# A change to a kernel

A Trainium2 kernel in Tile for eight cores. Each change is traced through the code before it is run; then its result is given, and at the end why.

## The reference

~~~python
import jax, jax.numpy as jnp
from jax import lax
import numpy as np
D_MODEL = 1024
BATCH = 1
SEQ = 256
DEPTH = 1
CHUNK = 64
N_META = 16
POOL_WIDTH = 512
POOL_WINDOWS = (2, 4, 8, 16)
POOL_GROUPS = len(POOL_WINDOWS)
POOL_GROUP_DIM = POOL_WIDTH // POOL_GROUPS
POOL_OUT_DIM = D_MODEL // POOL_GROUPS
CONV_WIDTH = 512
CONV_KERNEL = 31
N_BRANCHES = 2
IN_COLS = POOL_WIDTH + 2 * CONV_WIDTH + N_BRANCHES * D_MODEL
N_EXPERTS = 32
TOP_K = 4
D_EXPERT = D_MODEL
SWIGLU_LIMIT = 7.0
SWIGLU_ALPHA = 1.702
MOE_BLOCK = 256
RMS_EPS = 1e-5
LN_EPS = 1e-5
kernel_name = "hybrid_pool_conformerconv_moe_block"
def rmsnorm(x, g):
    xf = x.astype(jnp.float32)
    y = xf * lax.rsqrt(jnp.mean(xf * xf, axis=-1, keepdims=True) + RMS_EPS)
    return (y * g.astype(jnp.float32)).astype(x.dtype)
def pool_mixer(u, w_grp, scale):
    b, l, _ = u.shape
    uf = u.astype(jnp.float32)
    cs = jnp.cumsum(uf, axis=1)
    t = jnp.arange(1, l + 1, dtype=jnp.float32)[None, :, None]
    outs = []
    for g, w in enumerate(POOL_WINDOWS):
        c = cs[..., g * POOL_GROUP_DIM:(g + 1) * POOL_GROUP_DIM]
        c_prev = jnp.pad(c, ((0, 0), (w, 0), (0, 0)))[:, :l]
        mean = (c - c_prev) / jnp.minimum(t, float(w))
        outs.append(mean - uf[..., g * POOL_GROUP_DIM:(g + 1) * POOL_GROUP_DIM])
    d = jnp.stack(outs, axis=2).astype(u.dtype)
    y = jnp.einsum('blgc,gcd->blgd', d, w_grp).reshape(b, l, D_MODEL)
    return y * scale
def conformer_conv(v, gt, k_dw, b_dw, ln_g, ln_b, w_pw2, b_pw2):
    a = v * jax.nn.sigmoid(gt)
    c = lax.conv_general_dilated(
        a, k_dw[:, None, :], window_strides=(1,),
        padding=[(CONV_KERNEL - 1, 0)],
        dimension_numbers=('NWC', 'WIO', 'NWC'),
        feature_group_count=CONV_WIDTH) + b_dw
    cf = c.astype(jnp.float32)
    mu = jnp.mean(cf, axis=-1, keepdims=True)
    var = jnp.mean(jnp.square(cf - mu), axis=-1, keepdims=True)
    cn = ((cf - mu) * lax.rsqrt(var + LN_EPS) * ln_g.astype(jnp.float32)
          + ln_b.astype(jnp.float32)).astype(v.dtype)
    return jax.nn.silu(cn) @ w_pw2 + b_pw2
def moe_ffn(h, router_w, router_b, w_gu, b_gu, w_dn, b_dn):
    n_tok = h.shape[0]
    logits = h.astype(jnp.float32) @ router_w.astype(jnp.float32) + router_b.astype(jnp.float32)
    top_v, top_i = lax.top_k(logits, TOP_K)
    gates = jax.nn.softmax(top_v, axis=-1)
    n_assign = n_tok * TOP_K
    e_flat = top_i.reshape(-1)
    tok_flat = jnp.arange(n_assign, dtype=jnp.int32) // TOP_K
    g_flat = gates.reshape(-1)
    order = jnp.argsort(e_flat)
    se, stok, sg = e_flat[order], tok_flat[order], g_flat[order]
    counts = jnp.bincount(e_flat, length=N_EXPERTS)
    padded = (counts + MOE_BLOCK - 1) // MOE_BLOCK * MOE_BLOCK
    start = jnp.cumsum(counts) - counts
    pend = jnp.cumsum(padded)
    pstart = pend - padded
    dest = pstart[se] + jnp.arange(n_assign, dtype=jnp.int32) - start[se]
    n_blocks = -(-n_assign // MOE_BLOCK) + N_EXPERTS
    n_slots = n_blocks * MOE_BLOCK
    slot_tok = jnp.zeros((n_slots,), jnp.int32).at[dest].set(stok)
    slot_g = jnp.zeros((n_slots,), jnp.float32).at[dest].set(sg)
    block_e = jnp.minimum(
        jnp.searchsorted(pend, jnp.arange(n_blocks, dtype=pend.dtype) * MOE_BLOCK, side='right'),
        N_EXPERTS - 1)
    def expert_block(args):
        idx, gw, e = args
        xb = h[idx]
        gu = xb @ w_gu[e] + b_gu[e]
        gate, up = gu[:, :D_EXPERT], gu[:, D_EXPERT:]
        gate = jnp.minimum(gate, SWIGLU_LIMIT)
        up = jnp.clip(up, -SWIGLU_LIMIT, SWIGLU_LIMIT)
        act = (up + 1.0) * (gate * jax.nn.sigmoid(gate * SWIGLU_ALPHA))
        y = act @ w_dn[e] + b_dn[e]
        return y * gw[:, None].astype(y.dtype)
    y = lax.map(expert_block, (slot_tok.reshape(n_blocks, MOE_BLOCK),
                               slot_g.reshape(n_blocks, MOE_BLOCK), block_e))
    return jax.ops.segment_sum(y.reshape(n_slots, D_MODEL), slot_tok, num_segments=n_tok)
def setup_float32(seed: int = 0) -> dict:
    key = jax.random.key(0)
    ks = jax.random.split(key, 24)
    f32 = jnp.float32
    n = lambda k, s, sc: jax.random.normal(k, s, f32) * sc
    L_ = DEPTH
    return {
        "x": n(ks[0], (BATCH, SEQ, D_MODEL), 1.0),
        "meta_tokens": n(ks[1], (N_META, D_MODEL), 1.0),
        "norm_mix_g": 1.0 + n(ks[2], (L_, D_MODEL), 0.05),
        "w_in": n(ks[3], (L_, D_MODEL, IN_COLS), D_MODEL ** -0.5),
        "b_in": n(ks[4], (L_, IN_COLS), 0.02),
        "w_pool_grp": n(ks[5], (L_, POOL_GROUPS, POOL_GROUP_DIM, POOL_OUT_DIM), POOL_GROUP_DIM ** -0.5),
        "pool_scale": 1.0 + n(ks[6], (L_, D_MODEL), 0.1),
        "w_dwconv": n(ks[7], (L_, CONV_KERNEL, CONV_WIDTH), CONV_KERNEL ** -0.5),
        "b_dwconv": n(ks[8], (L_, CONV_WIDTH), 0.02),
        "conv_ln_g": 1.0 + n(ks[9], (L_, CONV_WIDTH), 0.05),
        "conv_ln_b": n(ks[10], (L_, CONV_WIDTH), 0.02),
        "w_pw2": n(ks[11], (L_, CONV_WIDTH, D_MODEL), CONV_WIDTH ** -0.5),
        "b_pw2": n(ks[12], (L_, D_MODEL), 0.02),
        "w_out": n(ks[13], (L_, D_MODEL, D_MODEL), D_MODEL ** -0.5),
        "norm_ffn_g": 1.0 + n(ks[14], (L_, D_MODEL), 0.05),
        "router_w": n(ks[15], (L_, D_MODEL, N_EXPERTS), D_MODEL ** -0.5),
        "router_b": n(ks[16], (L_, N_EXPERTS), 0.01),
        "w_gate_up": n(ks[17], (L_, N_EXPERTS, D_MODEL, 2 * D_EXPERT), D_MODEL ** -0.5),
        "b_gate_up": n(ks[18], (L_, N_EXPERTS, 2 * D_EXPERT), 0.02),
        "w_down": n(ks[19], (L_, N_EXPERTS, D_EXPERT, D_MODEL), D_EXPERT ** -0.5),
        "b_down": n(ks[20], (L_, N_EXPERTS, D_MODEL), 0.02),
        "norm_final_g": 1.0 + n(ks[21], (D_MODEL,), 0.05),
    }
def reference_float32(x, meta_tokens, norm_mix_g, w_in, b_in, w_pool_grp, pool_scale,
              w_dwconv, b_dwconv, conv_ln_g, conv_ln_b, w_pw2, b_pw2, w_out,
              norm_ffn_g, router_w, router_b, w_gate_up, b_gate_up, w_down, b_down,
              norm_final_g):
    bsz, seq, d = x.shape
    meta = jnp.broadcast_to(meta_tokens[None].astype(x.dtype), (bsz, N_META, d))
    h = jnp.concatenate([meta, x], axis=1)
    length = seq + N_META
    c0 = POOL_WIDTH
    c1 = c0 + CONV_WIDTH
    c2 = c1 + CONV_WIDTH
    c3 = c2 + D_MODEL
    for l in range(DEPTH):
        xn = rmsnorm(h, norm_mix_g[l])
        proj = xn @ w_in[l] + b_in[l]
        u = proj[..., :c0]
        v = proj[..., c0:c1]
        gt = proj[..., c1:c2]
        g_a = proj[..., c2:c3]
        g_b = proj[..., c3:]
        y_a = pool_mixer(u, w_pool_grp[l], pool_scale[l])
        y_b = conformer_conv(v, gt, w_dwconv[l], b_dwconv[l], conv_ln_g[l], conv_ln_b[l],
                             w_pw2[l], b_pw2[l])
        mixed = jax.nn.sigmoid(g_a) * y_a + jax.nn.sigmoid(g_b) * y_b
        h = h + mixed @ w_out[l]
        hn = rmsnorm(h, norm_ffn_g[l]).reshape(bsz * length, d)
        h = h + moe_ffn(hn, router_w[l], router_b[l], w_gate_up[l], b_gate_up[l],
                        w_down[l], b_down[l]).reshape(bsz, length, d)
    h = rmsnorm(h, norm_final_g)
    return h[:, N_META:]
_drawn_inputs = setup_float32
def setup_float32(seed=0):
    import zlib
    import numpy as np
    out = dict(_drawn_inputs(seed))
    spreads = {}
    factors = {'b_gate_up': 5.768, 'b_down': 6.568}
    for name, (base, spread) in spreads.items():
        noise = np.random.default_rng([zlib.crc32(name.encode()), seed]).standard_normal(out[name].shape)
        drawn = base * np.exp(spread * noise) if base else spread * noise
        out[name] = __import__('jax').numpy.asarray(drawn.astype(out[name].dtype))
    for name, factor in factors.items():
        out[name] = (out[name] * factor).astype(out[name].dtype)
    return out
def setup_inputs():
    return {k: jnp.asarray(v).astype(jnp.bfloat16) for k, v in setup_float32(0).items()}
def reference(**inputs):
    out = reference_float32(**{k: v.astype(jnp.float32) for k, v in inputs.items()})
    return jax.tree.map(lambda v: v.astype(jnp.bfloat16), out)
~~~

## The kernel

This version passes the check below. Parts that the changes do not touch are left out, as marked.

~~~python
import concourse.bass as bass
from concourse import mybir
BF = mybir.dt.bfloat16
F32 = mybir.dt.float32
HF = mybir.dt.float16
ALU = mybir.AluOpType
ACT = mybir.ActivationFunctionType
AX = mybir.AxisListType
C8 = ("core_a", "core_b", "hbm")
RG = [list(range(8))]
D = 1024
NM = 16
L = 272
NE = 4
CAP = 64
EPS = 1e-5
def input_shard_spec():
    return {
        "w_pool_grp": (None, ("core_a", "core_b"), None, "hbm"),
        "pool_scale": (None, C8),
        "w_dwconv": (None, None, C8),
        "b_dwconv": (None, C8),
# ... lines 23 to 30 left out
def kernel(tc, ins, outs):
    nc = tc.nc
    out = outs[0]
    def sync_dep(later, earlier, why):
        tc.add_manual_dep(
            later.ins, earlier.ins.name,
            mybir.DependencyInfo(mybir.DependencyClass.Sync, mybir.DependencyReason.DATA),
            reason=why)
    def after(later, earlier):
        tc.add_manual_dep(
            later.ins, earlier.ins.name,
            mybir.DependencyInfo(mybir.DependencyClass.NoSync, mybir.DependencyReason.DATA),
            reason="issue order")
    import contextlib
    with contextlib.ExitStack() as st:
        cst = st.enter_context(tc.tile_pool(name="cst", bufs=1))
        wp = st.enter_context(tc.tile_pool(name="wp", bufs=2))
        wpc = st.enter_context(tc.tile_pool(name="wpc", bufs=1))
        est = contextlib.ExitStack()
        sb = est.enter_context(tc.tile_pool(name="sb", bufs=1))
        c_all = cst.tile([128, 8, 128], HF, name="c_all")
        recv1 = cst.tile([128, 2048], HF, name="recv1")
        hn_all = cst.tile([128, 8, 256], HF, name="hn_all")
        g_all = cst.tile([128, 2, 32], F32, name="g_all")
        recv2 = cst.tile([128, 2048], HF, name="recv2")
        o_all = cst.tile([128, 8, 130], F32, name="o_all")
        ones = cst.tile([128, 128], BF, name="ones")
        nc.vector.memset(ones[:], 1.0)
        ident = cst.tile([128, 128], BF, name="ident")
        nc.gpsimd.affine_select(ident[:], ones[:], pattern=[[-1, 128]], base=0, channel_multiplier=1,
                                compare_op=ALU.is_equal, fill=0.0)
        identh = cst.tile([128, 128], HF, name="identh")
        nc.vector.tensor_copy(identh[:], ident[:])
        tri = cst.tile([128, 128], BF, name="tri")
        nc.gpsimd.affine_select(tri[:], ones[:], pattern=[[1, 128]], base=0, channel_multiplier=-1,
                                compare_op=ALU.is_gt, fill=0.0)
        iota1 = cst.tile([128, CAP], F32, name="iota1")
        nc.gpsimd.iota(iota1[:], pattern=[[1, CAP]], base=1, channel_multiplier=0,
                       allow_small_or_imprecise_dtypes=True)
        nhalf = cst.tile([128, 4], F32, name="nhalf")
        nc.vector.memset(nhalf[:], -0.5)
        eps1 = cst.tile([128, 1], F32, name="eps1")
        nc.vector.memset(eps1[:], EPS)
        warm = cst.tile([128, 4], F32, name="warm")
# ... lines 75 to 78 left out
        prev = []
        def paced(n, **kw):
            i_ = nc.sync.dma_start(**kw)
            if len(prev) >= 3:
                sync_dep(i_, prev[-3], "pace")
            prev.extend([i_] * n)
        def load_gu(e, pool, ks=range(8), pairs=0):
            if len(gu_t) == e:
                gu_t.append([])
            for k in ks:
                if k % 2 == 0:
                    t_ = pool.tile([128, 2, 2048], BF, name=f"gu{k}", tag=f"gu{k}")
                    gu_t[e] += [t_[:, 0], t_[:, 1]]
                    if k < pairs:
                        paced(2, out=t_[:], in_=wgu[0, e, k * 128:(k + 2) * 128, :].rearrange("(a p) n -> p a n", p=128))
                if k >= pairs:
                    paced(1, out=gu_t[e][k], in_=wgu[0, e, k * 128:(k + 1) * 128, :])
        def load_dn(e, pool, pairs=False):
            d_l = []
            if pairs:
                for k in range(2):
                    t_ = pool.tile([128, 2, 2, 1024], BF, name=f"dnp{k}", tag=f"dnp{k}")
# ... lines 101 to 105 left out
            for k in range(4):
                t_ = pool.tile([128, 2048], BF, name=f"dn{k}", tag=f"dn{k}")
# ... lines 108 to 117 left out
        xt = [sb.tile([128, D], BF, name=f"x{i}") for i in range(2)]
        xm = sb.tile([NM, D], BF, name="xm", tag="xm")
        w_in = sb.tile([128, 8, 512], BF, name="w_in")
        wi = ins["w_in"][0].rearrange("(k p) n -> p k n", p=128)
        rows = sb.tile([64, 128], BF, name="rows")
        b5 = sb.tile([1, 512], BF, name="b5")
# ... lines 124 to 147 left out
        bdw = sb.tile([1, 64], BF, name="bdw")
        nc.gpsimd.dma_start(out=bdw[:], in_=ins["b_dwconv"][:, :])
        w_pool = sb.tile([128, 128], BF, name="w_pool")
# ... lines 151 to 156 left out
        sel = cst.tile([128, 2, 32], HF, name="sel")
# ... lines 158 to 162 left out
        identf = cst.tile([128, 128], F32, name="identf")
        nc.vector.tensor_copy(identf[:], ident[:])
        m4 = cst.tile([128, 128], F32, name="m4")
        id32 = cst.tile([128, 32], F32, name="id32")
# ... lines 167 to 169 left out
        ident2 = cst.tile([128, 64], BF, name="ident2")
        nc.vector.tensor_tensor(ident2[:], ident[:, 0:64], ident[:, 64:128], op=ALU.add)
        ptab = cst.tile([128, 8, 4], F32, name="ptab")
# ... lines 173 to 175 left out
        pcoef = cst.tile([128, 4], F32, name="pcoef")
        vpid = nc.vector.partition_id()
        selx = cst.tile([128, 2, 32], BF, name="selx")
# ... lines 179 to 182 left out
        with tc.collective(replica_groups=RG, shared_outs=[c_all[:], recv1[:], hn_all[:], g_all[:], recv2[:], o_all[:]],
                           sems=9) as cc:
            s_c, s_r1, s_hn, s_g, s_f0, s_f2, s_f3, s_o, s_o3 = cc.sems
            with tc.psum_pool(name="psA", bufs=8) as pp:
                def bank(dt=F32):
                    n = 512 if dt == F32 else 1024
                    return pp.tile([128, n], dt, name="bank", tag="bank")
                pr_ps = bank(BF)
                nc.tensor.transpose(pr_ps[:, 0:64], rows[:], ident[0:64, 0:64])
                cols = cst.tile([128, 64], F32, name="cols")
# ... lines 193 to 195 left out
                onel = sb.tile([1, L], BF, name="onel")
                nc.vector.memset(onel[:], 1.0)
                ss = sb.tile([128, 3], F32, name="ss")
                nc.vector.memset(ss[:], 1.0)
                junk = sb.tile([128, D], BF, name="junk", tag="tA0")
                junk2 = sb.tile([128, D], BF, name="junk2", tag="tA1")
# ... lines 202 to 204 left out
                junk3 = sb.tile([NM, D], BF, name="junk3", tag="tC")
                nc.scalar.activation(junk3[:], xm[:], ACT.Square, accum_out=ss[0:NM, 2:3])
                rs = sb.tile([128, 3], F32, name="rs")
                nc.vector.tensor_scalar(rs[:], ss[:], 1.0 / D, EPS, op0=ALU.mult, op1=ALU.add)
                pow_i = nc.gpsimd.tensor_tensor(rs[:], rs[:], nhalf[:, 0:3], op=ALU.pow)
                wdiag = sb.tile([128, 16, 64], BF, name="wdiag")
# ... lines 211 to 213 left out
                after(wd_i, pow_i)
                def pool_dma(**kw):
                    after(nc.gpsimd.dma_start(**kw), wd_i)
                w_pw2 = sb.tile([128, 4, 128], BF, name="w_pw2")
                pool_dma(out=w_pw2[:], in_=ins["w_pw2"][0].rearrange("(p k) n -> p k n", k=4))
                lnr = sb.tile([1, 1024], BF, name="lnr")
                gfr = sb.tile([1, 1024], BF, name="gfr", tag="xm")
# ... lines 221 to 223 left out
                w_out = sb.tile([128, D], BF, name="w_out")
                pool_dma(out=w_out[:], in_=ins["w_out"][0])
                rw = sb.tile([128, 8, 32], BF, name="rw")
                pool_dma(out=rw[:], in_=ins["router_w"][0].rearrange("(p k) n -> p k n", k=8))
                rb = sb.tile([1, 32], BF, name="rb")
                pool_dma(out=rb[:], in_=ins["router_b"][:, :])
                bgu = cst.tile([9, NE, 2, 128], BF, name="bgu")
# ... lines 231 to 233 left out
                bdn = cst.tile([NE, D], BF, name="bdn")
                pool_dma(out=bdn[:], in_=ins["b_down"][0])
                gfin = sb.tile([4, 256], BF, name="gfin")
                pool_dma(out=gfin[:], in_=ins["norm_final_g"].rearrange("(q f) -> q f", q=4))
                e8 = cst.tile([9, 8, 64], BF, name="e8")
# ... lines 239 to 241 left out
                q4 = cst.tile([4, 4, 32], BF, name="q4")
# ... lines 243 to 246 left out
                xs = [sb.tile([128, D], HF, name=f"xs{i}", tag=f"tA{i}") for i in range(2)]
                xsm = sb.tile([NM, D], HF, name="xsm", tag="tC")
# ... lines 249 to 251 left out
                xT = sb.tile([128, 8, L], HF, name="xT", tag="tD")
                for k in range(8):
# ... lines 254 to 260 left out
                    else:
                        nc.vector.tensor_scalar(xT[:, k, :], tp[:, 0:L], g_mix(k), None, op0=ALU.mult)
                def proj(c0, t0):
                    ps = bank()
                    nc.tensor.matmul(ps[:, 0:L - t0], b5[:, c0:c0 + 128], onel[:, t0:L], start=True, stop=False)
                    for k in range(8):
                        nc.tensor.matmul(ps[:, 0:L - t0], w_in[:, k, c0:c0 + 128], xT[:, k, t0:L],
                                         start=False, stop=k == 7)
                    return ps
                ps_vg = proj(128, 0)
                a2 = sb.tile([128, 288], HF, name="a2")
                nc.vector.memset(a2[:], 0.0)
                sg = sb.tile([128, L], F32, name="sg", tag="sg")
                nc.scalar.activation(sg[0:64, :], ps_vg[64:128, 0:L], ACT.Sigmoid)
                nc.vector.tensor_tensor(a2[0:64, 14:14 + L], ps_vg[0:64, 0:L], sg[0:64, :], op=ALU.mult)
                nc.scalar.copy(a2[64:128, 13:13 + L], a2[0:64, 14:14 + L])
                ps_u = proj(0, 0)
                c_ps = bank()
                for t in range(2):
                    o_ = c_ps[:, t * 64:(t + 1) * 64]
                    nc.tensor.matmul(o_, ones[0:1, :], bdw[:], start=True, stop=False)
                    for pr in range(16):
                        k0 = 2 * pr + t * 128
                        nc.tensor.matmul(o_, a2[:, k0:k0 + 128], wdiag[:, pr, :], start=False, stop=pr == 15)
                c_sb = sb.tile([128, 128], HF, name="c_sb")
                nc.scalar.copy(c_sb[:], c_ps[:, 0:128])
                inc = cc.remote_dma_broadcast_einops(c_all[:], c_sb[:], remote_sem=s_c, repeat="R p f -> S p R f")
                cc.wait_inc(s_c, inc, acquire=[c_all[:]])
                rw32 = sb.tile([128, 8, 32], F32, name="rw32")
# ... lines 290 to 292 left out
                sga = sb.tile([128, 256], F32, name="sga")
                sgb = sb.tile([128, 256], F32, name="sgb")
                nc.scalar.activation(sga[:], ps_ga[:, 0:256], ACT.Sigmoid)
                nc.scalar.activation(sgb[:], ps_gb[:, 0:256], ACT.Sigmoid)
                u = sb.tile([128, L], F32, name="u", tag="u")
                nc.vector.tensor_copy(u[:], ps_u[:, 0:L])
                win = [u]
                for i, w in enumerate((1, 2, 4, 8)):
                    s_ = sb.tile([128, L], F32, name=f"win{i}", tag="win", bufs=3)
                    lo = 2 * w - 1
                    nc.vector.tensor_tensor(s_[:, lo:L], win[-1][:, lo:L], win[-1][:, lo - w:L - w], op=ALU.add)
                    win.append(s_)
                dacc = u
                for g in range(4):
                    n_ = sb.tile([128, 256], HF if g == 3 else F32, name=f"dacc{g}", tag="dacc", bufs=2)
                    nc.vector.scalar_tensor_tensor(out=n_[:], in0=win[g + 1][:, NM:L], scalar=pcoef[:, g:g + 1],
                                                   in1=u[:, NM:L] if g == 0 else dacc[:], op0=ALU.mult,
                                                   op1=ALU.subtract if g == 0 else ALU.add)
                    dacc = n_
                ya_ps = bank()
                nc.tensor.matmul(ya_ps[:, 0:256], w_pool[:], dacc[:], start=True, stop=True)
                m1 = sb.tile([128, 256], F32, name="m1")
                nc.vector.scalar_tensor_tensor(out=m1[:], in0=ya_ps[:, 0:256], scalar=cols[:, 16:17], in1=sga[:],
                                               op0=ALU.mult, op1=ALU.mult)
                ln_ps = bank()
                for k in range(16):
                    src = lnr[:, 0:512] if k < 4 else lnr[:, 512:1024] if k < 8 else gfr[:]
                    m = 4 if k < 8 else 8
                    nc.tensor.matmul(ln_ps[:, k:k + 1], src.rearrange("o (c k) -> o k c", k=m)[:, k % m, :], ones[0:1, 0:1],
                                     start=True, stop=True, skip_group_check=True)
                lnf = sb.tile([128, 16], F32, name="lnf")
                nc.scalar.copy(lnf[:], ln_ps[:, 0:16])
                st6 = sb.tile([128, 2, 6], F32, name="st6")
                mv = sb.tile([128, 2, 2], F32, name="mv")
                cn = sb.tile([128, 2, 512], HF, name="cn", tag="tA0")
                lrs = sb.tile([128, 2], F32, name="lrs")
                cview = c_all[:].rearrange("p r (t c) -> p t r c", t=2)
                ccop = sb.tile([128, 2, 512], HF, name="ccop", tag="tA1")
# ... lines 331 to 336 left out
                for t in range(2):
                    nc.vector.tensor_scalar(cn[:, t, :], ccop[:, t, :], mv[:, t, 0:1], lrs[:, t:t + 1],
                                            op0=ALU.subtract, op1=ALU.mult)
                sl = sb.tile([128, 4, 256], HF, name="sl", tag="tC")
                yb_ps = bank()
                for k in range(4):
                    tp = bank(HF)
                    for t in range(2):
                        nc.tensor.transpose(tp[:, t * 128:(t + 1) * 128], cn[:, t, :].rearrange("p (c k) -> p k c", k=4)[:, k, :], identh[:])
                    nc.scalar.activation(sl[:, k, :], tp[:, 0:256], ACT.Silu, scale=lnf[:, k:k + 1], bias=lnf[:, 4 + k:5 + k])
                    nc.tensor.matmul(yb_ps[:, 0:256], w_pw2[:, k, :], sl[:, k, :], start=k == 0, stop=k == 3)
                m2 = sb.tile([128, 256], F32, name="m2", tag="sg")
                nc.vector.scalar_tensor_tensor(out=m2[:], in0=yb_ps[:, 0:256], scalar=cols[:, 17:18], in1=sgb[:],
                                               op0=ALU.add, op1=ALU.mult)
                mixed = sb.tile([128, 256], HF, name="mixed")
                nc.vector.tensor_tensor(mixed[:], m1[:], m2[:], op=ALU.add)
                part1 = sb.tile([128, 2048], HF, name="part1", tag="tD")
# ... lines 354 to 368 left out
                gfb = cst.tile([128, 256], F32, name="gfb")
                nc.scalar.copy(gfb[:], gf_ps[:, 0:256])
                rb_ps = bank()
                nc.tensor.matmul(rb_ps[0:32, 0:32], ones[0:1, 0:32], rb[:], start=True, stop=True)
                rbb = sb.tile([32, 32], F32, name="rbb")
# ... lines 374 to 376 left out
                for t in range(2):
                    for q in range(4):
                        nc.tensor.matmul(hq_ps[q * 32:(q + 1) * 32, 0:256], selx[:, t, :], xt[t][:, q * 256:(q + 1) * 256],
                                         start=t == 0, stop=False, tile_position=(0, q * 32), skip_group_check=True)
                for t in range(2):
                    for k in range(8):
                        nc.tensor.matmul(hT_ps[:, k * 32:(k + 1) * 32],
                                         xt[t][:].rearrange("r (c k) -> r k c", k=8)[:, k, :], selx[:, t, :],
                                         start=t == 0 and k == 0, stop=False, skip_group_check=True)
                for t in range(2):
                    for q in range(4):
                        nc.tensor.matmul(hq_ps[q * 32:(q + 1) * 32, 0:256], sel[:, t, :],
                                         recv1[:, t * 1024 + q * 256:t * 1024 + (q + 1) * 256],
                                         start=False, stop=t == 1, tile_position=(0, q * 32), skip_group_check=True)
                for t in range(2):
                    for k in range(8):
                        nc.tensor.matmul(hT_ps[:, k * 32:(k + 1) * 32],
                                         recv1[:, t * 1024:(t + 1) * 1024].rearrange("r (c k) -> r k c", k=8)[:, k, :],
                                         sel[:, t, :],
                                         start=False, stop=t == 1, skip_group_check=True)
                hq = cst.tile([128, 256], F32, name="hq")
                nc.vector.tensor_copy(hq[:], hq_ps[:, 0:256])
                ssq = sb.tile([128, 1], F32, name="ssq")
                hjunk = sb.tile([128, 256], BF, name="hjunk")
                nc.scalar.activation(hjunk[:], hq_ps[:, 0:256], ACT.Square, accum_out=ssq[:])
                hgT = sb.tile([128, 8, 32], F32, name="hgT", tag="u")
                nc.vector.tensor_tensor(hgT[:], hT_ps[:, 0:256].rearrange("p (k t) -> p k t", k=8),
                                        lnf[:, 8:16].unsqueeze(2).to_broadcast([128, 8, 32]), op=ALU.mult)
                sm_ps = bank()
                nc.tensor.matmul(sm_ps[:, 0:1], m4[:], ssq[:], start=True, stop=True)
                hrs = sb.tile([128, 1], F32, name="hrs")
                nc.vector.tensor_scalar(hrs[:], sm_ps[:, 0:1], 1.0 / D, EPS, op0=ALU.mult, op1=ALU.add)
                nc.gpsimd.tensor_tensor(hrs[:], hrs[:], nhalf[:, 0:1], op=ALU.pow)
                hnq = sb.tile([128, 256], HF, name="hnq")
                nc.vector.tensor_scalar(hnq[:], hq[:], hrs[:], None, op0=ALU.mult)
                inc = cc.remote_dma_broadcast_einops(hn_all[:], hnq[:], remote_sem=s_hn,
                                                     repeat="R (i j) f -> S (R j) i f", sizes={"j": 16})
# ... lines 414 to 417 left out
                lg = sb.tile([32, 32], F32, name="lg")
                nc.vector.scalar_tensor_tensor(out=lg[:], in0=lg_ps[0:32, 0:32], scalar=hrs[0:32, :], in1=rbb[:],
                                               op0=ALU.mult, op1=ALU.add)
                m8 = sb.tile([32, 8], F32, name="m8")
                nc.vector.max(out=m8[:], in_=lg[:])
                nm = sb.tile([32, 1], F32, name="nm")
                nc.vector.tensor_scalar(nm[:], m8[:, 0:1], -1.0, None, op0=ALU.mult)
                ex = sb.tile([32, 32], F32, name="ex")
                nc.scalar.activation(ex[:], lg[:], ACT.Exp, bias=nm[:])
                exm = sb.tile([32, 32], F32, name="exm")
                es = sb.tile([32, 1], F32, name="es")
                nc.vector.scalar_tensor_tensor(out=exm[:], in0=lg[:], scalar=m8[:, 3:4], in1=ex[:], op0=ALU.is_ge,
                                               op1=ALU.mult, accum_out=es[:])
                nc.vector.reciprocal(es[:], es[:])
                gt = sb.tile([32, 32], F32, name="gt")
                nc.vector.tensor_scalar(gt[:], exm[:], es[:], None, op0=ALU.mult)
                inc = cc.remote_dma_broadcast_einops(g_all[:], gt[:], remote_sem=s_g,
                                                     repeat="R (t j) e -> S (R j) t e", sizes={"j": 16})
                cc.wait_inc(s_g, inc, acquire=[g_all[:]])
            est.close()
            wp3 = st.enter_context(tc.tile_pool(name="wp3", bufs=1, reuse_waits="tile"))
            lt = st.enter_context(tc.tile_pool(name="lt", bufs=1, reuse_waits="tile"))
# ... lines 440 to 442 left out
            with tc.psum_pool(name="acc", bufs=1) as pacc, tc.psum_pool(name="pf", bufs=1) as pf, \
                    tc.psum_pool(name="psB", bufs=3) as pp:
                def bank(dt=F32):
                    n = 512 if dt == F32 else 1024
                    return pp.tile([128, n], dt, name="bankB", tag="bankB")
                g4 = lt.tile([128, 2, 4], F32, name="g4")
                nc.vector.tensor_copy(g4[:], g_all[:, :, bass.ds(vpid * 4, 4)])
                g4b = lt.tile([128, 2, 4], BF, name="g4b")
                nc.vector.tensor_copy(g4b[:], g4[:])
                mk = lt.tile([128, 2, 4], BF, name="mk")
                nc.vector.tensor_scalar(mk[:], g4[:], 0.0, None, op0=ALU.is_gt)
                rk_ps = bank()
                nc.tensor.matmul(rk_ps[:, 0:4], tri[:], mk[:, 0, :], start=True, stop=True)
                nc.tensor.matmul(rk_ps[:, 4:8], tri[:], mk[:, 1, :], start=True, stop=False)
                nc.tensor.matmul(rk_ps[:, 4:8], ones[:], mk[:, 0, :], start=False, stop=True)
                pos = lt.tile([128, 8], F32, name="pos")
                nc.vector.scalar_tensor_tensor(out=pos[:], in0=rk_ps[:, 0:8], scalar=1.0,
                                               in1=mk[:].rearrange("p t e -> p (t e)"), op0=ALU.add, op1=ALU.mult)
                S = lt.tile([128, 8, CAP], HF, name="S")
                nc.vector.tensor_tensor(S[:], iota1[:].unsqueeze(1).to_broadcast([128, 8, CAP]),
                                        pos[:].unsqueeze(2).to_broadcast([128, 8, CAP]), op=ALU.is_equal)
                xg = lt.tile([128, 8, NE * CAP], HF, name="xg")
                for k in range(8):
# ... lines 466 to 471 left out
                    if k % 2:
                        nc.scalar.activation(xg[:, k, :], ps[:, 0:256], ACT.Copy, scale=g_ffn(k))
                    else:
                        nc.vector.tensor_scalar(xg[:, k, :], ps[:, 0:256], g_ffn(k), None, op0=ALU.mult)
                sgT = lt.tile([128, NE, 2, 128], HF, name="sgT")
                for t in range(2):
                    Sg = lt.tile([128, NE, 2, CAP], HF, name=f"Sg{t}")
                    nc.gpsimd.tensor_tensor(Sg[:, :, 0, :], S[:, t * 4:(t + 1) * 4, :],
                                            g4b[:, t, :].unsqueeze(2).to_broadcast([128, NE, CAP]), op=ALU.mult)
                    nc.gpsimd.tensor_copy(Sg[:, :, 1, :], Sg[:, :, 0, :])
                    ps = bank(HF)
                    for e in range(NE):
                        nc.tensor.transpose(ps[:, e * 128:(e + 1) * 128], Sg[:, e].rearrange("p a s -> p (a s)"),
                                            identh[:])
                    nc.vector.tensor_copy(sgT[:, :, t, :], ps[:, 0:512].rearrange("p (e n) -> p e n", e=NE))
                for t in range(2):
                    nc.tensor.matmul(rk_ps[0:1, 8:12], ones[:, 0:1], mk[:, t, :], start=t == 0, stop=t == 1)
                cntf = lt.tile([1, 8], F32, name="cntf")
                nc.vector.tensor_copy(cntf[:, 0:4], rk_ps[0:1, 8:12])
                nc.vector.tensor_reduce(out=cntf[:, 4:5], in_=rk_ps[0:1, 8:12], axis=AX.X, op=ALU.max)
                cnt_i = lt.tile([1, 8], mybir.dt.int32, name="cnt_i")
                nc.vector.tensor_copy(cnt_i[:, 0:5], cntf[:, 0:5])
                cnt = nc.values_load(cnt_i[0:1, 4:5], min_val=0, max_val=256)
                g4T = lt.tile([4, 2, 128], BF, name="g4T")
# ... lines 496 to 499 left out
                acc = [[pacc.tile([128, 512], F32, name=f"acc{t}{h}") for h in range(2)] for t in range(2)]
                for t in range(2):
                    for h in range(2):
                        nc.tensor.matmul(acc[t][h][:], g4T[:, t, :], bdn[:].rearrange("e (q h f) -> e q h f", h=2, f=128)[:, :, h, :], start=True, stop=False,
                                         skip_group_check=True)
                def act(pg, pu, sfx, last=False):
                    n = 1 if sfx else 2
                    ga = lt.tile([128, 512], HF, name="ga" + sfx, bufs=n)
                    nc.vector.tensor_scalar(ga[:], pg[:], 7.0, None, op0=ALU.min)
                    sg_ = lt.tile([128, 512], HF, name="sgm" + sfx, bufs=n)
                    sig_i = nc.scalar.activation(sg_[:], ga[:], ACT.Sigmoid, scale=1.702)
                    if last:
                        after(nc.scalar.activation(warm[:], ones[:, 0:4], ACT.Sqrt), sig_i)
                    up = lt.tile([128, 512], HF, name="up" + sfx, bufs=n)
                    nc.vector.tensor_scalar(up[:], pu[:], 8.0, -6.0, op0=ALU.min, op1=ALU.max)
                    nc.vector.tensor_tensor(ga[:], up[:], ga[:], op=ALU.mult)
                    av = lt.tile([128, 8, CAP], HF, name="av" + sfx, bufs=n)
                    nc.vector.tensor_tensor(av[:].rearrange("p m s -> p (m s)"), ga[:], sg_[:], op=ALU.mult)
                    return av
                def gate_up(e):
                    pg, pu = bank(), bank()
                    for gi, ps in ((0, pg), (1, pu)):
                        nc.tensor.matmul(ps[:], bgu[:, e, gi, :], e8[:].rearrange("a b c -> a (b c)"), start=True,
                                         stop=False, skip_group_check=True)
                    for k in range(8):
                        if k == 4:
                            yield
                        for gi, ps in ((0, pg), (1, pu)):
                            for m in range(8):
                                c0 = gi * 1024 + m * 128
                                nc.tensor.matmul(ps[:, m * CAP:(m + 1) * CAP], gu_t[e][k][:, c0:c0 + 128],
                                                 xg[:, k, e * CAP:(e + 1) * CAP],
                                                 start=False, stop=k == 7, skip_group_check=True)
                    yield act(pg, pu, "", e == NE - 1)
                def down(av, dw, sfx=""):
                    py = bank()
                    for k in range(8):
                        for h in range(2):
                            nc.tensor.matmul(py[h * 64:(h + 1) * 64, :], av[:, k, :],
                                             dw[k // 2][:, k % 2, :].rearrange("p (q h f) -> p q h f", h=2,
                                                                                               f=128)[:, :, h, :],
                                             start=k == 0, stop=k == 7, tile_position=(0, h * 64), skip_group_check=True)
                    ysb = lt.tile([128, 512], HF, name="ysb" + sfx, bufs=1 if sfx else 2)
                    nc.scalar.copy(ysb[:], py[:])
                    return ysb
                def combine(sc, ysb):
                    for t in range(2):
                        for h in range(2):
                            nc.tensor.matmul(acc[t][h][:], sc(t)[h * 64:(h + 1) * 64, :],
                                             ysb[h * 64:(h + 1) * 64, :], start=False, stop=False,
                                             tile_position=(h * 64, 0), skip_group_check=True)
                def down_q(c, av):
                    py = bank()
                    for k in range(8):
                        for h in range(2):
                            nc.tensor.matmul(py[h * 64:(h + 1) * 64, 0:128], av[:, k, :],
                                             dn_t[NE - 1][c][:, k, h * 128:(h + 1) * 128], start=k == 0, stop=k == 7,
                                             tile_position=(0, h * 64), skip_group_check=True)
                    yq = lt.tile([128, 128], HF, name="yq", bufs=2)
                    if c == 1:
                        nc.vector.tensor_copy(yq[:], py[:, 0:128])
                    else:
                        nc.scalar.copy(yq[:], py[:, 0:128])
                    return yq
                def combine_q(c, yq):
                    for t in range(2):
                        for h in range(2):
                            nc.tensor.matmul(acc[t][h][:, c * 128:(c + 1) * 128], sgT[h * 64:(h + 1) * 64, NE - 1, t, :],
                                             yq[h * 64:(h + 1) * 64, :], start=False, stop=True,
                                             tile_position=(h * 64, 0), skip_group_check=True)
                fgu_ = wp.tile([128, 2, 2048], BF, name="gu0", tag="gu0")
                fgu = [fgu_[:, k] for k in range(2)]
                fdn = [wp.tile([128, 2048], BF, name=f"dn{k}", tag=f"dn{k}") for k in range(4)]
                def overflow():
                    with tc.If(cnt > CAP, preferred_fallthrough_block=False), tc.For_i(0, NE, 1) as e:
                        pe = lt.tile([128, 2], F32, name="pe")
                        nc.vector.tensor_copy(pe[:].unsqueeze(2), pos[:].rearrange("p (t e) -> p t e", t=2)[:, :, bass.ds(e, 1)])
                        ge = lt.tile([128, 2], F32, name="ge")
                        nc.vector.tensor_copy(ge[:].unsqueeze(2), g4[:, :, bass.ds(e, 1)])
                        be = lt.tile([9, 2, 128], BF, name="be")
                        nc.vector.tensor_copy(be[:], bgu[:, bass.ds(e, 1)].rearrange("m a g p -> m (a g) p"))
                        ce = nc.values_load(cnt_i[0:1, bass.ds(e, 1)], min_val=0, max_val=256)
                        with tc.For_i(CAP, ce, CAP):
                            nc.vector.tensor_scalar(pe[:], pe[:], -float(CAP), None, op0=ALU.add)
                            So = lt.tile([128, 2, CAP], HF, name="So")
                            nc.vector.tensor_tensor(So[:], iota1[:].unsqueeze(1).to_broadcast([128, 2, CAP]),
                                                    pe[:].unsqueeze(2).to_broadcast([128, 2, CAP]), op=ALU.is_equal)
                            Sgo = lt.tile([128, 2, 2, CAP], HF, name="Sgo")
                            for a in range(2):
                                nc.vector.tensor_tensor(Sgo[:, :, a, :], So[:], ge[:].unsqueeze(2).to_broadcast(
                                    [128, 2, CAP]), op=ALU.mult)
                            ps = bank()
                            for k in range(8):
# ... lines 593 to 596 left out
                            xo = lt.tile([128, 8, CAP], HF, name="xo")
                            nc.vector.tensor_tensor(xo[:], ps[:].rearrange("p (k s) -> p k s", k=8),
                                                    cols[:, 8:16].unsqueeze(2).to_broadcast([128, 8, CAP]), op=ALU.mult)
                            ps = bank(HF)
                            for t in range(2):
                                nc.tensor.transpose(ps[:, t * 128:(t + 1) * 128], Sgo[:, t].rearrange("p a s -> p (a s)"),
                                                    identh[:])
                            sgo = lt.tile([128, 2, 128], HF, name="sgo")
                            nc.vector.tensor_copy(sgo[:].rearrange("p t n -> p (t n)"), ps[:, 0:256])
                            pg, pu = bank(), bank()
                            for gi, ps in ((0, pg), (1, pu)):
                                nc.tensor.matmul(ps[:], be[:, gi, :], e8[:].rearrange("a b c -> a (b c)"), start=True,
                                                 stop=False, skip_group_check=True)
                            with tc.For_i(0, 8, 2) as k:
                                xk = lt.tile([128, 2, CAP], HF, name="xk")
                                nc.vector.tensor_copy(xk[:], xo[:, bass.ds(k, 2), :])
                                for a in range(2):
                                    nc.gpsimd.dma_start(out=fgu[a], in_=wgu[0, bass.ds(e, 1), bass.ds((k + a) * 128, 128), :]
                                                        .rearrange("a p n -> (a p) n"))
                                for a in range(2):
                                    for gi, ps in ((0, pg), (1, pu)):
                                        for m in range(8):
                                            c0 = gi * 1024 + m * 128
                                            nc.tensor.matmul(ps[:, m * CAP:(m + 1) * CAP], fgu[a][:, c0:c0 + 128],
                                                             xk[:, a, :], start=False, stop=True, skip_group_check=True)
                            for k in range(4):
                                nc.gpsimd.dma_start(
                                    out=fdn[k][:].rearrange("p (a n) -> p a n", a=2),
                                    in_=wdn[0, bass.ds(e, 1), k * 256:(k + 1) * 256, :].rearrange("o (a p) n -> p (o a) n", p=128))
                            av = act(pg, pu, "o")
                            yo = down(av, [t_[:].rearrange("p (a n) -> p a n", a=2) for t_ in fdn], "o")
                            combine(lambda t: sgo[:, t, :], yo)
                f_a = pf.tile([128, 512], F32, name="f_a")
                def residual(h, ps):
                    nc.tensor.matmul(ps[:, 0:128], identf[:], hq[:, h * 128:(h + 1) * 128], start=True, stop=False,
                                     skip_group_check=True)
                fjunk = lt.tile([128, 256], BF, name="fjunk")
                oq = lt.tile([128, 130], F32, name="oq")
                def send_f(qs, sem):
                    r = slice(qs[0] * 512, (qs[-1] + 1) * 512)
                    return cc.remote_dma_broadcast_einops(
                        recv2[:, r], part2[:, qs[0]:qs[-1] + 1].rearrange("p q t f -> p (q t f)"), remote_sem=sem,
                        rearrange="R (S j) f -> S (R j) f")
                def sum_q(qs):
                    for h, ps in enumerate((f_a, f_b)):
                        for t in range(2):
                            for q in qs:
                                o = q * 512 + t * 256 + h * 128
                                nc.tensor.matmul(ps[q * 32:(q + 1) * 32, 0:128], sel[:, t, :], recv2[:, o:o + 128],
                                                 start=False, stop=t == 1, tile_position=(0, q * 32),
                                                 skip_group_check=True)
                def send_o(qs, sem):
                    r = slice(qs[0] * 32, (qs[-1] + 1) * 32)
                    gain = []
                    for h, ps in ((1, f_b), (0, f_a)):
                        gain.append(nc.vector.tensor_tensor(oq[r, h * 64:(h + 1) * 64].bitcast(BF), ps[r, 0:128],
                                                            gfb[r, h * 128:(h + 1) * 128], op=ALU.mult))
                    after(gain[1], gain[0])
                    for h, ps in ((0, f_a), (1, f_b)):
                        nc.scalar.activation(fjunk[r, h * 128:(h + 1) * 128], ps[r, 0:128], ACT.Square,
                                             accum_out=oq[r, 128 + h:129 + h])
                    return cc.remote_dma_broadcast_einops(
                        o_all[:, qs[0] * 2:qs[-1] * 2 + 2, :], oq[r, :], remote_sem=sem,
                        repeat="R (i j) f -> S (R j) i f", sizes={"j": 16})
                def evac(c0, c1):
                    for t in range(2):
                        for h, cp in ((0, nc.vector.tensor_copy), (1, nc.scalar.copy)):
                            cp(part2[:, c0:c1, t, h * 128:(h + 1) * 128],
                               acc[t][h][:, c0 * 128:c1 * 128].rearrange("p (q f) -> p q f", f=128))
                with tc.manual_schedule(engines={mybir.EngineType.PE}):
                    residual(0, f_a)
                    g = [gate_up(e) for e in range(NE)]
                    run = lambda e: [v for v in g[e]][-1]
                    av0 = run(0)
                    av1 = run(1)
                    y0 = down(av0, dn_t[0])
                    av2 = run(2)
                    combine(lambda t: sgT[:, 0, t, :], y0)
                    y1 = down(av1, dn_t[1])
                    combine(lambda t: sgT[:, 1, t, :], y1)
                    overflow()
                    next(g[3])
                    y2 = down(av2, dn_t[2])
                    av3 = next(g[3])
                    combine(lambda t: sgT[:, 2, t, :], y2)
                    part2 = lt.tile([128, 4, 2, 256], HF, name="part2")
                    y0 = down_q(0, av3)
                    y1 = down_q(1, av3)
                    combine_q(0, y0)
                    combine_q(1, y1)
                    evac(0, 2)
                    inc0 = send_f([0, 1], s_f0)
                    f_b = bank()
                    residual(1, f_b)
                    y2 = down_q(2, av3)
                    combine_q(2, y2)
                    evac(2, 3)
                    inc2 = send_f([2], s_f2)
                    y3 = down_q(3, av3)
                    combine_q(3, y3)
                    evac(3, 4)
                    inc3 = send_f([3], s_f3)
                    cc.wait_inc(s_f0, inc0, acquire=[recv2[:, 0:1024]])
                    sum_q([0, 1])
                    cc.wait_inc(s_f2, inc2, acquire=[recv2[:, 1024:1536]])
                    sum_q([2])
                    inco = send_o([0, 1, 2], s_o)
                    cc.wait_inc(s_f3, inc3, acquire=[recv2[:, 1536:2048]])
                    sum_q([3])
                    inco3 = send_o([3], s_o3)
                cc.wait_inc(s_o, inco, acquire=[o_all[:, 0:6, :]])
                cc.wait_inc(s_o3, inco3, acquire=[o_all[:, 6:8, :]])
                ssa = lt.tile([128, 2], F32, name="ssa")
                nc.vector.tensor_reduce(out=ssa[:], in_=o_all[:, :, 128:130].rearrange(
                    "p (q t) o -> p t q o", t=2), axis=AX.XY, op=ALU.add)
                nc.scalar.activation(ssa[:], ssa[:], ACT.Sqrt, scale=1.0 / D, bias=eps1[:])
                nc.vector.reciprocal(ssa[:], ssa[:])
                oo = lt.tile([128, 2, 4, 256], BF, name="oo", tag="xg")
                ov = out[0].rearrange("(t p) d -> p t d", t=2)
                ob = o_all[:].bitcast(BF).rearrange("p (q t) f -> p t q f", t=2)
                for t, qa, qb, eng in ((0, 0, 2, nc.vector), (0, 2, 4, nc.scalar), (1, 0, 4, nc.vector)):
                    o_ = oo[:, t, qa:qb]
                    if eng is nc.vector:
                        nc.vector.tensor_scalar(o_, ob[:, t, qa:qb, 0:256], ssa[:, t:t + 1], None, op0=ALU.mult)
                    else:
                        nc.scalar.activation(o_, ob[:, t, qa:qb, 0:256], ACT.Copy, scale=ssa[:, t:t + 1])
                    nc.sync.dma_start(out=ov[:, t, qa * 256:qb * 256], in_=o_.rearrange("p q f -> p (q f)"))
~~~

## The check

Each version is built for the chip and then run in the instruction-level simulator with its race detector on. The run must end, and the outputs must be finite and agree with the reference within bounds. A version can fail by a data race, a semaphore race, a deadlock, NaN or inf, wrong values, a read of memory that it has not written, or a refusal by the build. The simulator fills memory that was never written with NaN and refuses most reads of bytes that still belong to an earlier tile. Tile gives a tile its slot at its first write; tiles of one tag take their slots in the order in which the code first writes them, while other ready work may be reordered; a deadlock over slots is found when the kernel is built. The race detector takes semaphore waits and drains, with what follows from them, as order. Queue order serves between TensorE's matmuls and transposes, except in the row-tile case below; on another engine it does not order a compute instruction's write after an earlier compute instruction's read, whatever the distance. It also counts as data races, when nothing orders them, two engines on one PSUM bank and 32-partition quadrant, reads included; two matmuls from different row tiles of one tiling mode into one bank and quadrant; and two Pool instructions in which different Q7 cores both read or both write the same 16 partitions, the cores being counted from each operand's start partition. A wait on an engine's compute instruction covers its earlier compute instructions. Most reads of SBUF or PSUM bytes last written under another tensor's name are refused, padding included.

## Change 1, to the kernel above

~~~diff
--- before.py
+++ after.py
@@ -647,14 +647,15 @@
                                                  skip_group_check=True)
                 def send_o(qs, sem):
                     r = slice(qs[0] * 32, (qs[-1] + 1) * 32)
-                    gain = []
-                    for h, ps in ((1, f_b), (0, f_a)):
-                        gain.append(nc.vector.tensor_tensor(oq[r, h * 64:(h + 1) * 64].bitcast(BF), ps[r, 0:128],
-                                                            gfb[r, h * 128:(h + 1) * 128], op=ALU.mult))
-                    after(gain[1], gain[0])
-                    for h, ps in ((0, f_a), (1, f_b)):
-                        nc.scalar.activation(fjunk[r, h * 128:(h + 1) * 128], ps[r, 0:128], ACT.Square,
-                                             accum_out=oq[r, 128 + h:129 + h])
+                    def gain(h, ps):
+                        return nc.vector.tensor_tensor(oq[r, h * 64:(h + 1) * 64].bitcast(BF), ps[r, 0:128],
+                                                       gfb[r, h * 128:(h + 1) * 128], op=ALU.mult)
+                    def square(h, ps):
+                        return nc.scalar.activation(fjunk[r, h * 128:(h + 1) * 128], ps[r, 0:128], ACT.Square,
+                                                    accum_out=oq[r, 128 + h:129 + h])
+                    first = gain(1, f_b), square(0, f_a)
+                    after(gain(0, f_a), first[0])
+                    after(square(1, f_b), first[1])
                     return cc.remote_dma_broadcast_einops(
                         o_all[:, qs[0] * 2:qs[-1] * 2 + 2, :], oq[r, :], remote_sem=sem,
                         repeat="R (i j) f -> S (R j) i f", sizes={"j": 16})
@@ -663,6 +664,10 @@
                         for h, cp in ((0, nc.vector.tensor_copy), (1, nc.scalar.copy)):
                             cp(part2[:, c0:c1, t, h * 128:(h + 1) * 128],
                                acc[t][h][:, c0 * 128:c1 * 128].rearrange("p (q f) -> p q f", f=128))
+                def keep_warm(n):
+                    for _ in range(n):
+                        nc.tensor.matmul(f_a[:, 256:512], identh[:], xg[:, 0, :], start=False, stop=True,
+                                         skip_group_check=True)
                 with tc.manual_schedule(engines={mybir.EngineType.PE}):
                     residual(0, f_a)
                     g = [gate_up(e) for e in range(NE)]
@@ -678,6 +683,7 @@
                     next(g[3])
                     y2 = down(av2, dn_t[2])
                     av3 = next(g[3])
+                    keep_warm(9)
                     combine(lambda t: sgT[:, 2, t, :], y2)
                     part2 = lt.tile([128, 4, 2, 256], HF, name="part2")
                     y0 = down_q(0, av3)
~~~

### Trace

1. The diff, hunk by hunk.
 - `send_o`: the loop of two gains and the loop of two squares become helpers `gain` and `square`. They are traced as gain(1, f_b), square(0, f_a), gain(0, f_a), square(1, f_b), with two `after` edges. Touched: PSUM `f_a` and `f_b` columns 0:128, SBUF `oq`, `fjunk`, `gfb`.
 - New `keep_warm(n)`: matmuls into `f_a[:, 256:512]`, stationary `identh`, moving `xg[:, 0, :]`, `start=False, stop=True`.
 - One call `keep_warm(9)` between `av3 = next(g[3])` and the combine of expert 2.
 No pool, tag, semaphore or tile declaration changes.

2. Does `send_o` still write the same bytes? `oq` is [128, 130] F32. gain(1) writes words 64:128 viewed as 128 BF values, gain(0) writes words 0:64, square(0) writes word 128 as its accumulator and square(1) writes word 129. That is 64+64+1+1 = 130, the whole row. The function bodies match the removed loop bodies with the same h/ps pairs, (0, f_a) and (1, f_b). The broadcast of `oq[r, :]` reads all four results, and Tile tracks those writes. `fjunk` gets disjoint halves 0:128 and 128:256. Values are unchanged.

3. Do DVE and ACT meet in one PSUM bank? Before, each bank was read by its gain first and by its square afterwards. Now:
 - bank of `f_b`: gain(1) on DVE, then square(1) on ACT;
 - bank of `f_a`: square(0) on ACT, then gain(0) on DVE.
 Read against read on one bank and quadrant does count as a collision; the Trainium skill's PSUM page says ScalarE-read with VectorE-read raises the error. The kernel adds no semaphore of its own here, so the order has to come from Tile, which serializes a same-bank pair of two engines within a tensor in traced order. gain(0, f_a) thus waits for square(0, f_a), and square(1, f_b) waits for gain(1, f_b). The pairs that may run together, gain(1) on f_b with square(0) on f_a, and gain(0) on f_a with square(1) on f_b, are in two live PSUM tiles, hence in two banks.

4. Can the two `after` edges close a cycle? Edges: gain(0) after gain(1) on DVE, square(1) after square(0) on ACT, gain(0) after square(0), square(1) after gain(1). Every edge runs from an earlier traced instruction to a later one: sources {gain(1), square(0)}, sinks {gain(0), square(1)}. The graph has no cycle. Each call's result is handed to `after` at once, with `.ins` as at `after(nc.scalar.activation(warm[:], ...), sig_i)`. A square carries `accum_out`; should the returned handle be either part of such a pair, the edge still goes forward.

5. Second trip, `send_o([3], s_o3)`: r = 96:128. `sum_q([3])` writes quadrant 3 of f_a and f_b; the first call had r = 0:96. Quadrants are disjoint, and where the tracker goes by bank it only adds waits in traced order: sum_q([3]) after the first four readers, then the second four after sum_q([3]). `oq` rows 96:128 and 0:96 are disjoint, so the in-flight send of the first rows is not overwritten. Nothing here can wait backwards.

6. Engine rules of the moved instructions: the gain has one PSUM input `ps[r, 0:128]` and one SBUF input `gfb`, both starting on partition 0 or 96; its output is in SBUF. That is one PSUM tensor input, the allowed number. The square reads PSUM and writes SBUF. Neither operand set differs from the removed ones.

7. `keep_warm`, operand legality. Stationary `identh` [128,128] HF, moving `xg[:, 0, :]` [128, 256] HF, since `xg` is `[128, 8, NE * CAP]` with NE*CAP = 256. Output 128 x 256 F32: columns 256:512 are bytes 1024:2048 of `f_a`'s bank, ending exactly at the bank's 2 KiB. `identh` was written at the head by `nc.vector.tensor_copy`, and `xg[:, 0, :]` by the k = 0 trip of the gather loop, the even branch. gate_up had read it already, so it is under its own name.

8. Does `start=False` on never-written columns read NaN? The first PE instruction in the manual block is `residual(0, f_a)`: `start=True`, output `f_a[:, 0:128]`, all 128 partitions. Per the PSUM rules, that clears the written bits over the whole 2 KiB bank in all four quadrants and sets only columns 0:128. The first keep_warm matmul therefore finds clear bits at 256:512 and overwrites; matmuls 2 to 9 add, reaching 9 times `xg`'s first slab, finite. PE order is that of the code under `manual_schedule(engines={mybir.EngineType.PE})`, so residual precedes. The `hT_ps` group earlier has the same shape: `start=t == 0 and k == 0`, fresh columns at `start=False`.

9. Does keep_warm disturb the partial sum in `f_a[:, 0:128]`? Without start it clears no bits, so columns 0:128 keep their bits set and residual data intact. `sum_q` writes `ps[q * 32:(q + 1) * 32, 0:128]` with `start=False` and adds, as before. Had `start=True` been used, the residual would have been lost; the printed line has `start=False`. Readers in `send_o` take columns 0:128 only, so the junk is not read.

10. Row tiles: keep_warm contracts over 128 partitions, residual too, and `sum_q` uses row position 0 with 128 rows. No other row tile enters `f_a`. The following combine uses `tile_position=(h * 64, 0)` but lands in the `acc` banks. Neighbours on PE before are gate_up(3)'s matmuls into bankB tiles. No PSUM conflict arises, since no other engine reads f_a until after `sum_q`.

11. Slots. `oo` takes tag `xg` in `lt` with bufs=1. Its first write comes after both `s_o` waits, far after keep_warm; xg's release now depends on keep_warm's matmuls, which wait for nothing later. The three bankB slots are not touched by keep_warm, so pg, pu of expert 3 and py rotate as before. `f_a` is the sole tile of `pf`.

12. The `If`/`For_i` of `overflow()` stands between residual and keep_warm. Part of its body is left out; its printed lines use bank() tiles and acc, and f_a is created after that function's text. `input_shard_spec` and `load_dn` have no bearing on this.

13. Weighing. The riskiest new access is the accumulate onto unwritten `f_a[:, 256:512]`; it is closed by `nc.tensor.matmul(ps[:, 0:128], identf[:], ..., start=True` in residual, ahead on PE. Next is the swapped reader order on f_a, left to Tile's bank serialization in traced order. No fault was found; the forecast is that the version passes.

Verdict before the run: it passes the check (chance of passing: 93 in 100).

### Result

The version passed the check.

## Why change 1 passed

A near version gave wrong values:

~~~text
AssertionError: relative error 6.906596e-01 > 2e-2
assert 0.6906595787482739 < 0.02
~~~

From that version to this one:

~~~diff
--- before.py
+++ after.py
@@ -667,5 +667,5 @@
                 def keep_warm(n):
                     for _ in range(n):
-                        nc.tensor.matmul(f_a[:, 256:512], identh[:], xg[:, 0, :], start=True, stop=True,
+                        nc.tensor.matmul(f_a[:, 256:512], identh[:], xg[:, 0, :], start=False, stop=True,
                                          skip_group_check=True)
                 with tc.manual_schedule(engines={mybir.EngineType.PE}):
~~~

The easiest place to break was the residual that waits in `f_a`. `residual(0, f_a)` puts its product in `f_a[:, 0:128]` with `start=True`, long before `sum_q` adds to it with `start=False`. The nine added matmuls fall between the two and write `f_a[:, 256:512]`, in the same bank.

The Trainium skill's PSUM page gives the rule: a start clears the written bits over the whole 2 KiB bank in every quadrant written, whichever columns the output names. A matmul without it adds where the bit is set and overwrites where it is clear. So the line that keeps this right is `nc.tensor.matmul(f_a[:, 256:512], identh[:], xg[:, 0, :], start=False, stop=True,`. Columns 256:512 have clear bits after `residual`, so the first matmul overwrites and the other eight add, into columns that `send_o` never reads.

The near version differs in that flag alone and ended with relative error 6.906596e-01. With `start=True` the bits of columns 0:128 are cleared, the t=0 matmul of `sum_q` overwrites the residual, and half 0 of every output quarter lacks `hq`. The message names no bank, but the single differing flag pins it.

The reordered readers in `send_o` stay safe because each bank's two readers are serialized in traced order.

On a chip. No chip run of this version is shown, and a pass in the simulator leaves that open.

The trace in hindsight. The forecast was right. Steps 8 and 9 decided it: step 8 found clear bits at columns 256:512 after `residual`, and step 9 said that with `start=True` "the residual would have been lost", which is what the near version shows. The pass settles in the simulator the open points of steps 3 and 4, the swapped readers of `f_a` and the two `after` edges. Step 12 touches `overflow`, whose body is partly left out, but the verdict did not rest on it.

To carry over. When filler matmuls go into unused columns of a PSUM bank that holds an open accumulation, check that they do not set the start flag, which clears the bits of the whole bank in every quadrant written, and that an earlier start has left their own columns clear.
